# A change to a kernel

A Trainium2 kernel in Tile for eight cores. Each change is traced through the code before it is run; then its result is given, and at the end why.

## The inputs

From the reference program:

~~~python
D_MODEL = 1024
BATCH = 1
SEQ = 512
DEPTH = 1
DEC_BATCH = 1
DEC_SEQ = 1024
PAST_LEN = 128
MIX_WIDTH = D_MODEL
FNET_WIDTH = MIX_WIDTH // 2
FNET_GROUPS = 4
FNET_GROUP_DIM = FNET_WIDTH // FNET_GROUPS
HGRN_WIDTH = MIX_WIDTH - FNET_WIDTH
HGRN_HEADS = 4
HGRN_DK = 128
HGRN_DV = HGRN_WIDTH // HGRN_HEADS
QK_WIDTH = HGRN_HEADS * HGRN_DK
V_WIDTH = HGRN_HEADS * HGRN_DV
IN_WIDTH = FNET_WIDTH + 3 * QK_WIDTH + 2 * V_WIDTH
CHUNK = 64
N_EXPERTS = 16
EC_CAPACITY_FACTOR = 2
D_FF_EXPERT = 2 * D_MODEL
RMS_EPS = 1e-6
kernel_name = "fnet_hgrn2_expert_choice_hybrid_encoder"
_drawn_inputs = setup_float32
def setup_float32(seed: int = 0) -> dict:
    key = jax.random.key(0)
    ks = jax.random.split(key, 15)
    f32 = jnp.float32
    def dense(k, shape, fan_in):
        return jax.random.normal(k, shape, f32) * fan_in ** -0.5
    def gain(k, shape):
        return 1.0 + 0.02 * jax.random.normal(k, shape, f32)
    return {
        "x_prompt": jax.random.normal(ks[0], (BATCH, SEQ, D_MODEL), f32),
        "x_sample": jax.random.normal(ks[1], (DEC_BATCH, DEC_SEQ, D_MODEL), f32),
        "norm_mix": gain(ks[2], (DEPTH, D_MODEL)),
        "w_in": dense(ks[3], (DEPTH, D_MODEL, IN_WIDTH), D_MODEL),
        "w_fnet": dense(ks[4], (DEPTH, FNET_GROUPS, FNET_GROUP_DIM, FNET_GROUP_DIM), FNET_GROUP_DIM),
        "lb_fwd": 1.0 + 0.1 * jax.random.normal(ks[5], (DEPTH, QK_WIDTH), f32),
        "lb_bwd": 1.0 + 0.1 * jax.random.normal(ks[6], (DEPTH, QK_WIDTH), f32),
        "hgrn_out_norm": gain(ks[7], (DEPTH, HGRN_DV)),
        "w_out": dense(ks[8], (DEPTH, MIX_WIDTH, D_MODEL), MIX_WIDTH),
        "norm_ffn": gain(ks[9], (DEPTH, D_MODEL)),
        "w_router": dense(ks[10], (DEPTH, D_MODEL, N_EXPERTS), D_MODEL),
        "w_gate": dense(ks[11], (DEPTH, N_EXPERTS, D_MODEL, D_FF_EXPERT), D_MODEL),
        "w_up": dense(ks[12], (DEPTH, N_EXPERTS, D_MODEL, D_FF_EXPERT), D_MODEL),
        "w_down": dense(ks[13], (DEPTH, N_EXPERTS, D_FF_EXPERT, D_MODEL), D_FF_EXPERT),
        "norm_final": gain(ks[14], (D_MODEL,)),
    }
def setup_float32(seed=0):
    import zlib
    import numpy as np
    out = dict(_drawn_inputs(seed))
    spreads = {}
    factors = {'norm_mix': 3.246, 'hgrn_out_norm': 5.335, 'norm_ffn': 3.715, 'norm_final': 2.872}
    for name, (base, spread) in spreads.items():
        noise = np.random.default_rng([zlib.crc32(name.encode()), seed]).standard_normal(out[name].shape)
        drawn = base * np.exp(spread * noise) if base else spread * noise
        out[name] = __import__('jax').numpy.asarray(drawn.astype(out[name].dtype))
    for name, factor in factors.items():
        out[name] = (out[name] * factor).astype(out[name].dtype)
    return out
def setup_inputs():
    return {k: jnp.asarray(v).astype(jnp.bfloat16) for k, v in setup_float32(0).items()}
~~~

## The kernel

This version passes the check below. Parts that the changes do not touch are left out, as marked.

~~~python
import numpy as np
import concourse.bass as bass
import concourse.tile as tile
from concourse import mybir
from concourse.kernels.custom_comms.mesh import tile_mesh_allgather_device, tile_mesh_alltoall_device
F32 = mybir.dt.float32
F16 = mybir.dt.float16
BF16 = mybir.dt.bfloat16
ACT = mybir.ActivationFunctionType
ALU = mybir.AluOpType
AX = mybir.AxisListType
GROUPS = [list(range(8))]
D, KT = 1024, 8
NS, NP = 512, 256
NT = NS + NP
NCH = 6
DBG = None
def input_shard_spec():
    return {
        "x_prompt": (None, "hbm", None),
        "x_sample": (None, "hbm", None),
        "w_gate": (None, ("core_a", "core_b", "hbm"), None, None),
        "w_up": (None, ("core_a", "core_b", "hbm"), None, None),
        "w_down": (None, ("core_a", "core_b", "hbm"), None, None),
    }
# ... lines 26 to 39 left out
    def dft(n, rows):
        a = 2 * np.pi * (np.outer(np.arange(n), np.arange(n)) % n) / n
        m = np.stack([np.cos(a), -np.sin(a)], 1)
        return m.reshape(2, rows, 128, 2, n).transpose(0, 2, 1, 3, 4).reshape(2, 128, rows * 2 * n).astype(np.float16)
# ... lines 44 to 47 left out
def kernel(tc, ins, outs):
    nc = tc.nc
    v_, s_, g_, te, sy = nc.vector, nc.scalar, nc.gpsimd, nc.tensor, nc.sync
    def dbg(name, ap):
        if DBG is not None:
            t = nc.dram_tensor("dbg_" + name, list(ap.shape), ap.dtype, kind="Internal")
            sy.dma_start(out=t[:], in_=ap)
            DBG.append("dbg_" + name)
# ... lines 56 to 68 left out
    with es:
        cp = es.enter_context(tc.tile_pool(name="const", bufs=1))
        wp = es.enter_context(tc.tile_pool(name="w", bufs=8))
        ps = es.enter_context(tc.tile_pool(name="ps", bufs=2, space=bass.MemoryType.PSUM))
        def mm(shape, dt=F32):
            return ps.tile(shape, dt, name="mm", tag="mm", bufs=2)
        def tp(shape, dt=F16):
            return ps.tile(shape, dt, name="tp", tag="tp", bufs=2)
        def acc(shape, dt=F32):
            return ps.tile(shape, dt, name="acc", tag="acc", bufs=1)
        c16 = cp.tile([128, c16_np.shape[1]], F16, name="c16")
# ... lines 80 to 83 left out
        id32 = cp.tile([128, 128], F32, name="id32")
        eps = cp.tile([128, 1], F32, name="eps")
        v_.memset(eps[:], 1e-6)
        per = cp.tile([128, 2], F32, name="per")
        m01 = per[:, 0:2]
        nmv = cp.tile([128, 2, KT], BF16, name="nmv")
        nmf = cp.tile([128, 2, KT], F32, name="nmf")
        on_ = cp.tile([128, 1], BF16, name="on_")
        mo = cp.tile([128, 2], F32, name="mo")
        wr = cp.tile([128, KT, 16], BF16, name="wr")
        wrn = cp.tile([128, KT, 16], F16, name="wrn")
        nlb = cp.tile([128, D], BF16, name="nlb")
        x1s = cp.tile([128, D], F16, name="x1s")
        x1p = cp.tile([128, D], F16, name="x1p")
        def wtile(pool=None):
            return wp.tile([128, 4096], BF16, name="w", tag="w") if pool is None else pool.tile([128, 4096], BF16, name="w2", tag="w2")
        W = {}
        def keep_busy(n, pool=None):
            p = (pool or tp)([128, 512], F32)
            for _ in range(n):
                te.matmul(p[:], lhsT=ident, rhs=c16[:, 0:512], start=True, stop=True)
        def rsqrt(out, ms, P):
            s_.activation(out=out, in_=ms, func=ACT.Sqrt, bias=eps[0:P, 0:1])
            v_.reciprocal(out=out, in_=out)
        dmy = cp.tile([128, 8], F32, name="dmy")
        def warm(i, func, src):
            s_.activation(out=dmy[:, i:i + 1], in_=src, func=func, scale=0.0, bias=eps[:, 0:1])
        def load_w(e, which, q, pool=None):
            src = ins[which][0, e]
            t = wtile(pool)
            if which == "w_down":
                v = t[:].rearrange("p (k d) -> p k d", k=4)
                sap = src[q * 512:(q + 1) * 512, :].rearrange("(k p) d -> p k d", p=128)
            else:
                v = t[:].rearrange("p (k f) -> p k f", k=8)
                sap = src[:, q * 512:(q + 1) * 512].rearrange("(k p) f -> p k f", p=128)
            W[(e, which, q)] = v
            sy.dma_start(out=v, in_=sap)
        mix = ExitStack()
        mp = mix.enter_context(tc.tile_pool(name="mix", bufs=1))
        early = ExitStack()
        ep = early.enter_context(tc.tile_pool(name="early", bufs=1))
        xt = [ep.tile([128, D], BF16, name=f"x{i}") for i in range(6)]
        wsec = [ep.tile([128, KT, 128], BF16, name=f"ws{i}") for i in range(4)]
        wvg = ep.tile([128, KT, 256], BF16, name="wvg")
        wsrc = ins["w_in"][0].rearrange("(k p) (s c) -> p k s c", p=128, c=512)
        def load_x(i):
            sy.dma_start(out=xt[i][:], in_=ins["x_sample"][0, i * 128:(i + 1) * 128, :] if i < 4 else ins["x_prompt"][0, (i - 4) * 128:(i - 3) * 128, :])
        def load_sec(q, dst, eng):
            eng.dma_start(out=dst, in_=wsrc[:, :, q, bass.ds(hh * 128, 128)])
        wf = mp.tile([128, 128], BF16, name="wf")
        xos = mp.tile([128, D], BF16, name="xos")
        xop = mp.tile([128, D], BF16, name="xop")
# ... lines 137 to 176 left out
        E_ = mybir.EngineType
        man = ExitStack()
        man.enter_context(tc.manual_schedule(engines={E_.DVE, E_.Activation, E_.PE, E_.Pool}))
        warm(0, ACT.Sigmoid, eps[:, 0:1])
        cold = cp.tile([128, 512], F16, name="cold")
        v_.memset(cold[:], 0.0)
        mhalf = cp.tile([128, 4], F32, name="mhalf")
        v_.memset(mhalf[:], -0.5)
        A5 = mp.tile([128, NCH, 128], F16, name="A5")
        A6 = mp.tile([128, NCH, 128], F16, name="A6")
# ... lines 187 to 189 left out
        def warm_pe(n):
            for _ in range(n):
                te.matmul(pc[:], lhsT=cold[:, 0:128], rhs=cold[:], start=True, stop=True)
        warm_pe(6)
        identb = cp.tile([128, 128], BF16, name="identb")
        v_.tensor_copy(out=identb[:], in_=ident)
        v_.tensor_copy(out=nmf[:, 0, :], in_=nmv[:, 0, :])
        ss = ep.tile([128, 6], F32, name="ss")
        rs = ep.tile([128, 6], F32, name="rs")
        rsB = ep.tile([128, NT], F32, name="rsB")
        xT = ep.tile([128, KT, NT], F16, name="xT")
        def square(i, on_act):
            junk = ep.tile([128, D], BF16, name="junk", tag="junk", bufs=2)
            if on_act:
                s_.activation(out=junk[:], in_=xt[i][:], func=ACT.Square, scale=1.0 / 32, accum_out=ss[:, i:i + 1])
            else:
                v_.scalar_tensor_tensor(out=junk[:], in0=xt[i][:], scalar=1.0 / D, in1=xt[i][:], op0=ALU.mult, op1=ALU.mult, accum_out=ss[:, i:i + 1])
        def x_in(i):
            pt = (tp, tp, acc, mm, tp, tp)[i]([128, KT, 128], BF16)
            for k in range(KT):
                te.transpose(pt[:, k, :], xt[i][:, k * 128:(k + 1) * 128], identb[:])
            return pt
        def x_out(i, pt, on_act):
            (s_.copy if on_act else v_.tensor_copy)(out=xT[:, :, i * 128:(i + 1) * 128], in_=pt[:])
        def fold(w):
            g_.tensor_tensor(out=w.bitcast(F16), in0=w, in1=nmf[:, 0, :].rearrange("p (k o) -> p k o", o=1).to_broadcast([128, KT, 128]), op=ALU.mult)
        def spread(a, b):
            p = acc([128, b - a, 128], F32)
            for i in range(a, b):
                te.matmul(p[:, i - a, :], lhsT=rs[:, i:i + 1].to_broadcast([128, 128]), rhs=id32[:], start=True, stop=True)
            s_.copy(out=rsB[:, a * 128:b * 128], in_=p[:].rearrange("p a b -> p (a b)"))
        def inv_rms(a, b):
            g_.tensor_scalar(out=rs[:, a:b], in0=ss[:, a:b], scalar1=1e-6, scalar2=None, op0=ALU.add)
            g_.tensor_tensor(out=rs[:, a:b], in0=rs[:, a:b], in1=mhalf[:, 0:b - a], op=ALU.pow)
# ... lines 224 to 246 left out
        mark = cp.tile([1, 64], F32, name="mark")
        @contextmanager
        def sp_after(ap, hops=1):
            for h in range(hops):
                src = ap if h == 0 else mark[0:1, 16 * (h - 1):16 * h].bitcast(ap.dtype)[:, 0:ap.shape[1]]
                ins_ = sy.dma_start(out=mark[0:1, 16 * h:16 * (h + 1)].bitcast(ap.dtype)[:, 0:ap.shape[1]], in_=src)
            with tc.issue_after(ins_.ins):
                yield
        def proj_part(p, sec, a, b, k0=0, k1=KT):
            for k in range(k0, k1):
                te.matmul(p[:, a:b], lhsT=wsec[sec][:].bitcast(F16)[:, k, :], rhs=xT[:, k, a:b], start=(k == 0), stop=(k == KT - 1))
        def proj_T(sec):
            p = mm([128, NT])
            proj_part(p, sec, 0, 512)
            proj_part(p, sec, 512, 768)
            return p
        def scaled(p):
            z = ep.tile([128, NT], F32, name="z", tag="z", bufs=2)
            for a, b in ((0, 512), (512, 768)):
                v_.tensor_tensor(out=z[:, a:b], in0=p[:, a:b], in1=rsB[:, a:b], op=ALU.mult)
            return z
        ff = mp.tile([128, NT], F32, name="ff")
        fb = mp.tile([128, NT], F32, name="fb")
        KR = mp.tile([128, NT], F16, name="KR")
        KP = mp.tile([128, NT], F16, name="KP")
        QP = mp.tile([128, NT], F16, name="QP")
        QR = mp.tile([128, NT], F16, name="QR")
        q16 = mp.tile([128, NT], F16, name="q16")
        kd = mp.tile([128, NT], F16, name="kd")
        uT = mp.tile([128, NT], F16, name="uT")
        vt = mp.tile([128, NCH, 128], F16, name="vt")
        gate = mp.tile([128, NCH, 128], F32, name="gate")
        sg = mp.tile([128, NT], F32, name="sg")
        pre = mp.tile([128, 2, NCH], F32, name="pre")
        CW = mp.tile([128, 256], F16, name="CW")
        ab = mp.tile([128, NCH, 256], F16, name="ab")
        sendF = mp.tile([128, 8, 192], F16, name="sendF")
        recvX = mp.tile([128, 8, 512], F16, name="recvX")
        recvF = mp.tile([128, 8, 192], F16, name="recvF")
        recvS = mp.tile([128, 8, 128], F16, name="recvS")
        recvP = mp.tile([128, 8, 64], F16, name="recvP")
        affS = cp.tile([128, 8, 17], F32, name="affS")
        affP = cp.tile([128, 8, 17], F32, name="affP")
        h2d = nc.dram_tensor("h2d", [1536, D], F16, kind="Internal")
        h2dS, h2dP = h2d[0:1024, :], h2d[1024:1536, :]
        sF = sendF[:].rearrange("p (h j) n -> p h j n", j=2)
        orders = (((0, 1, 2, 3), (4, 5)), ((3, 2, 1, 0), (5, 4)))
        def vg(c0, n):
            p = (mm if n == 4 else tp)([128, n, 256], F32)
            for c in range(n):
                for k in range(KT):
                    te.matmul(p[:, c, :], lhsT=xT[:, k, (c0 + c) * 128:(c0 + c + 1) * 128], rhs=wvg[:].bitcast(F16)[:, k, :], start=(k == 0), stop=(k == KT - 1))
            return p
        def vt_out(p, c0, cs):
            for c in cs:
                s_.activation(out=vt[:, c0 + c, :], in_=p[:, c, 0:128], func=ACT.Copy, scale=rs[:, c0 + c:c0 + c + 1])
        def gate_sig(p, c0, cs):
            for c in cs:
                s_.activation(out=gate[:, c0 + c, :], in_=p[:, c, 128:256], func=ACT.Sigmoid, scale=rs[:, c0 + c:c0 + c + 1])
        def vg_act(p, c0, cs):
            vt_out(p, c0, cs)
            gate_sig(p, c0, cs)
        def vg_mul(p, c0, cs):
            for c in cs:
                v_.scalar_tensor_tensor(out=gate[:, c0 + c, :], in0=p[:, c, 128:256], scalar=rs[:, c0 + c:c0 + c + 1], in1=gate[:, c0 + c, :], op0=ALU.mult, op1=ALU.mult)
        def f_ab(c0):
            p = tp([128, 2, 256], F32)
            for c in range(2):
                te.matmul(p[:, c, :], lhsT=uT[:, (c0 + c) * 128:(c0 + c + 1) * 128], rhs=CW[:], start=True, stop=True)
            def out():
                for c in range(2):
                    s_.activation(out=ab[:, c0 + c, :], in_=p[:, c, :], func=ACT.Copy, scale=rs[:, c0 + c:c0 + c + 1])
            return out
        fill, post = [], []
        def f_evac():
            while post:
                post.pop(0)()
        def f_fill(n):
            for _ in range(min(n, len(fill))):
                fill.pop(0)()
        def f_dft(b):
            hold = {}
            steps = [(kt, cs) for kt in range(4 if b < 2 else 2) for cs in range(2)]
            def one(i, kt, cs):
                if i == 0:
                    hold["p"] = tp([128, 512], F32)
                p = hold["p"]
                rhs = (dS, dS2)[kt // 2][:, kt % 2, cs, b * 512:(b + 1) * 512] if b < 2 else dP[:, kt, cs, :]
                te.matmul(p[:], lhsT=ab[:, kt + (4 if b == 2 else 0), cs * 128:(cs + 1) * 128], rhs=rhs, start=(i == 0), stop=(i == len(steps) - 1))
                if i == len(steps) - 1:
                    post.append(lambda: evac(p))
            def evac(p):
                if True:
                    if b < 2:
                        s_.activation(out=sF[:, :, b, 0:128], in_=p[:].rearrange("p (h n) -> p h n", h=4), func=ACT.Copy, scale=float(1024 ** -0.5))
                    else:
                        for j in range(2):
                            s_.activation(out=sF[:, :, j, 128:192], in_=p[:, j * 256:(j + 1) * 256].rearrange("p (h n) -> p h n", h=4), func=ACT.Copy, scale=float(512 ** -0.5))
            for i, (kt, cs) in enumerate(steps):
                fill.append(lambda i=i, kt=kt, cs=cs: one(i, kt, cs))
        TFs, TBs, Kxs = [ff], [fb], []
        def vw(t, m):
            return t[:].rearrange("p (b s m) -> p b s m", s=2, m=m)
        def upd(t, side, T, m, eng):
            nb = NT // (2 * m)
            o = vw(t, m)[:, :, side, :]
            Tv = T[:].rearrange("p (b s) -> p b s", s=2)
            eng.tensor_tensor(out=o, in0=o, in1=Tv[:, :, 1 - side:2 - side].to_broadcast([128, nb, m]), op=ALU.mult)
        def decay(T, nm_, l, eng):
            T2 = mp.tile([128, NT // (2 << l)], F32, name=f"{nm_}{l}")
            Tv = T[l][:].rearrange("p (b s) -> p b s", s=2)
            eng.tensor_tensor(out=T2[:], in0=Tv[:, :, 0], in1=Tv[:, :, 1], op=ALU.mult)
            T.append(T2)
        ccs = ExitStack()
        cc = ccs.enter_context(tc.collective(replica_groups=GROUPS, shared_outs=[recvX[:], recvF[:], recvS[:], recvP[:], affS[:], affP[:], h2dS, h2dP], sems=8, stream="mix"))
        def send(i, dst, src, how, arrive):
            inc = cc.remote_dma_broadcast_einops(dst, src, remote_sem=cc.sems[i], **how)
            return lambda: cc.wait_inc(cc.sems[i], inc, acquire=[arrive])
        ALLG, A2A = {"repeat": "R p f -> S p R f"}, {"rearrange": "R p S f -> S p R f"}
        p = mm([128, NT])
        proj_part(p, 2, 0, 512)
        pt5 = x_in(5)
        x_out(4, pt4, True)
        x_out(5, pt5, False)
        spread(0, 4)
        proj_part(p, 2, 512, 768)
        spread(4, 6)
        p3 = mm([128, NT])
        proj_part(p3, 3, 0, 512)
        proj_part(p3, 3, 512, 768)
        pu = proj_T(0)
        p_cw = tp([128, 256], F32)
        te.matmul(p_cw[:, 0:128], lhsT=CCSC[:, 0:128], rhs=wf[:], start=True, stop=True)
        te.matmul(p_cw[:, 128:256], lhsT=CCSC[:, 128:256], rhs=wf[:], start=True, stop=True)
        pvs = vg(0, 4)
        for l in range(7):
            Kxs.append(mp.tile([128, NT], F16, name=f"Kx{l}"))
        def kx_f(l):
            s_.copy(out=vw(Kxs[l], 1 << l)[:, :, 0, :], in_=vw(KR, 1 << l)[:, :, 0, :])
        def kx_b(l):
            g_.tensor_copy(out=vw(Kxs[l], 1 << l)[:, :, 1, :], in_=vw(KP, 1 << l)[:, :, 1, :])
        z = scaled(p)
        s_.activation(out=ff[:], in_=z[:], func=ACT.Sigmoid)
        s_.activation(out=KR[:], in_=z[:], func=ACT.Sigmoid, scale=-1.0)
        kx_f(0)
        s_.activation(out=kd[:], in_=z[:], func=ACT.Sigmoid, scale=-1.0)
        for l in range(2):
            decay(TFs, "TF", l, v_)
        upd(KR, 0, TFs[0], 1, v_)
        kx_f(1)
        for l in range(2, 5):
            decay(TFs, "TF", l, v_)
        z = scaled(p3)
        upd(KR, 0, TFs[1], 2, v_)
        s_.activation(out=fb[:], in_=z[:], func=ACT.Sigmoid)
        s_.activation(out=KP[:], in_=z[:], func=ACT.Sigmoid, scale=-1.0)
        for l in range(5, 7):
            decay(TFs, "TF", l, v_)
        kx_f(2)
        decay(TBs, "TB", 0, v_)
        decay(TBs, "TB", 1, v_)
        pvp = pq = ab0 = ab2 = None
        for l in range(7):
            m = 1 << l
            kx_b(l)
            if l == 0:
                v_.tensor_tensor(out=kd[:], in0=kd[:], in1=KP[:], op=ALU.add)
                s_.copy(out=uT[:], in_=pu[:])
                s_.copy(out=CW[:], in_=p_cw[:])
                ab0 = f_ab(0)
                pq = acc([128, NT])
                proj_part(pq, 1, 0, 512)
                proj_part(pq, 1, 512, 768)
                ab2 = f_ab(2)
            if l >= 2:
                upd(KR, 0, TFs[l], m, v_)
                if l < 6:
                    kx_f(l + 1)
            upd(KP, 1, TBs[l], m, v_)
            if 1 <= l < 6:
                decay(TBs, "TB", l + 1, g_)
            if l == 3:
                vg_act(pvs, 0, (0,))
            if l == 4:
                vg_act(pvs, 0, (1,))
            if l == 5:
                vg_act(pvs, 0, (2, 3))
        z = scaled(pq)
        ab0()
        Kt, pts = [], []
        for d, Ks in ((0, KR), (1, KP)):
            pts.append(tp([128, 1024], F16))
            for c in range(NCH):
                te.transpose(pts[d][:, c * 128:(c + 1) * 128], Ks[:, c * 128:(c + 1) * 128], ident)
            Kt.append(mp.tile([128, NCH, 128], F16, name=f"Kt{d}"))
            if d == 0:
                ab2()
        pvp = vg(4, 2)
        s_.copy(out=Kt[0][:].rearrange("p a b -> p (a b)"), in_=pts[0][:, 0:768])
        v_.tensor_copy(out=Kt[1][:].rearrange("p a b -> p (a b)"), in_=pts[1][:, 0:768])
        s_.activation(out=sg[:], in_=z[:], func=ACT.Sigmoid)
        vg_mul(pvs, 0, (0, 1, 2, 3))
        v_.tensor_tensor(out=q16[:], in0=z[:], in1=sg[:], op=ALU.mult)
        v_.tensor_tensor(out=QP[:], in0=q16[:], in1=ff[:], op=ALU.mult)
        vt_out(pvp, 4, (0, 1))
        for d, (T, order) in enumerate(((TFs[7], orders[0]), (TBs[7], orders[1]))):
            for seq in order:
                g_.tensor_copy(out=pre[:, d, seq[0]:seq[0] + 1], in_=m01[:, 1 - d:2 - d])
                for n, c in list(enumerate(seq))[1:]:
                    g_.tensor_tensor(out=pre[:, d, c:c + 1], in0=pre[:, d, seq[n - 1]:seq[n - 1] + 1], in1=T[:, seq[n - 1]:seq[n - 1] + 1], op=ALU.mult)
        g_.tensor_tensor(out=QR[:], in0=q16[:], in1=fb[:], op=ALU.mult)
        for b in range(3):
            f_dft(b)
        St = {}
        xsend = mp.tile([128, 4, 128], F16, name="xsend")
        Us, first = [], {}
        for d in (1, 0):
            U = mm([128, NCH, 128]) if d == 0 else acc([128, NCH, 128])
            for c in range(NCH):
                te.matmul(U[:, c, :], lhsT=Kt[d][:, c, :], rhs=vt[:, c, :], start=True, stop=True)
            Us.insert(0, U)
        for ti, seq in enumerate(orders[1]):
            first[(1, ti)] = mp.tile([128, 128], F32, name=f"S1{seq[0]}")
            s_.copy(out=first[(1, ti)][:], in_=Us[1][:, seq[0], :])
        U0 = mp.tile([128, NCH, 128], F32, name="U0")
        s_.copy(out=U0[:], in_=Us[0][:])
        Us[0] = U0
        for ti, seq in enumerate(orders[0]):
            first[(0, ti)] = U0[:, seq[0], :]
        gate_sig(pvp, 4, (0, 1))
        warm(2, ACT.Sqrt, eps[:, 0:1])
        def s_chain(d):
            T = (TFs[7], TBs[7])[d]
            for ti, seq in enumerate(orders[d]):
                St[(d, seq[0])] = None
                prev = first[(d, ti)][:] if d else first[(d, ti)]
                for n, c in list(enumerate(seq))[1:]:
                    nxt = xsend[:, d * 2 + ti, :] if n == len(seq) - 1 else mp.tile([128, 128], F32, name=f"S{d}{c}")[:]
                    v_.scalar_tensor_tensor(out=nxt, in0=prev, scalar=T[:, c:c + 1], in1=Us[d][:, c, :], op0=ALU.mult, op1=ALU.add)
                    St[(d, c)] = prev
                    prev = nxt
        early.close()
        kqs = ExitStack()
        kq = kqs.enter_context(tc.tile_pool(name="rank", bufs=1, side="right"))
        md = mix.enter_context(tc.tile_pool(name="mid", bufs=1))
        sendS = md.tile([128, 8, 128], F16, name="sendS")
        sendP = md.tile([128, 8, 64], F16, name="sendP")
        Sin = md.tile([128, 512], F16, name="Sin")
        S16s = {}
        def s_in():
            g_.tensor_copy(out=Sin[:], in_=recvX[:, bass.ds(peer, 1), :].rearrange("p o f -> p (o f)"))
        def s_start(c):
            for d in range(2):
                S16 = S16s[(d, c)] = md.tile([128, 128], F16, name=f"S16{d}{c}")
                si = Sin[:, (d * 2 + c // 4) * 128:(d * 2 + c // 4 + 1) * 128]
                if St[(d, c)] is None:
                    s_.activation(out=S16[:], in_=si, func=ACT.Copy, scale=pre[:, d, c:c + 1])
                else:
                    v_.scalar_tensor_tensor(out=S16[:], in0=si, scalar=pre[:, d, c:c + 1], in1=St[(d, c)], op0=ALU.mult, op1=ALU.add)
        def states():
            for c in range(NCH):
                for d in range(2):
                    te.matmul(oacc[:, c, :], lhsT=(QP, QR)[d][:, c * 128:(c + 1) * 128], rhs=S16s[(d, c)][:], start=False, stop=(d == 1), skip_group_check=True)
        if True:
            def scores(lvl):
                p = mm([128, NCH, 128])
                for side, Q in ((0, QR), (1, QP)):
                    if lvl == 7:
                        if side:
                            for c in range(NCH):
                                te.matmul(p[:, c, :], lhsT=kd[:, c * 128:(c + 1) * 128], rhs=q16[:, c * 128:(c + 1) * 128], start=True, stop=True)
                        continue
                    m = 1 << lvl
                    nb = 64 // m
                    for c in range(NCH):
                        te.matmul(p[:, c, :].rearrange("p (b s m) -> p b s m", s=2, m=m)[:, :, side, :], lhsT=Kxs[lvl][:, c * 128:(c + 1) * 128],
                                  rhs=vw(Q, m)[:, c * nb:(c + 1) * nb, side, :], start=True, stop=True)
                return p
            def evac(p, lvl):
                if lvl in (5, 6):
                    A = (A5, A6)[lvl - 5]
                    m = 1 << lvl
                    for b in range(128 // m):
                        s_.copy(out=A[b * m:(b + 1) * m, :, (b ^ 1) * m:((b ^ 1) + 1) * m], in_=p[b * m:(b + 1) * m, :, (b ^ 1) * m:((b ^ 1) + 1) * m])
                else:
                    A = md.tile([128, NCH, 128], F16, name="A", tag="A", bufs=4)
                    s_.copy(out=A[:], in_=p[:])
                    v_.tensor_tensor(out=A[:], in0=A[:], in1=masks[:, lvl:lvl + 1, :].to_broadcast([128, NCH, 128]), op=ALU.mult)
                return A
            def apply(A, lvl):
                for c in range(NCH):
                    te.matmul(oacc[:, c, :], lhsT=A[:, c, :], rhs=vt[:, c, :], start=(lvl == 7 and c in (0, 4)), stop=False, skip_group_check=True)
            s_chain(1)
            vg_mul(pvp, 4, (0, 1))
            s_chain(0)
            got_x = send(0, recvX[:], xsend[:].rearrange("p a b -> p (a b)"), ALLG, recvX[:])
            p7 = scores(7)
            ab4 = f_ab(4)
            ab4()
            pend = []
            for l in range(7):
                p = scores(l)
                upd(QR, 0, TBs[l], 1 << l, v_ if l > 4 else g_)
                upd(QP, 1, TFs[l], 1 << l, v_)
                if l == 0:
                    pend.append((evac(p7, 7), 7))
                    oacc = acc([128, NCH, 128])
                if l == 5:
                    f_evac()
                pend.append((evac(p, l), l))
                f_evac()
                if l:
                    apply(*pend.pop(0))
                f_fill(1 if l else 4)
                if l == 4:
                    got_x()
                    s_in()
                if l >= 5:
                    for c in range(3 * l - 15, 3 * l - 12):
                        s_start(c)
            apply(*pend.pop(0))
            f_fill(2)
            apply(*pend.pop(0))
            states()
            f_fill(20)
        with sp_after(xsend[0:1, 1, 0:16]):
            load_w(0, "w_up", 0)
            load_w(0, "w_gate", 1)
        g_.tensor_scalar(out=mo[:], in0=m01, scalar1=on_[:, 0:1], scalar2=None, op0=ALU.mult)
        g_.tensor_copy(out=nmf[:, 1, :], in_=nmv[:, 1, :])
        g_.tensor_tensor(out=wrn[:], in0=wr[:], in1=nmf[:, 1, :].rearrange("p (k o) -> p k o", o=1).to_broadcast([128, KT, 16]), op=ALU.mult)
        yF = md.tile([128, 4, 256], F16, name="yF")
        def y_f():
            got_f()
            rv = recvF[:].rearrange("p (h j) f -> p h j f", j=2)
            v_.tensor_tensor(out=yF[:, :, 0:128], in0=rv[:, :, 0, 0:128], in1=rv[:, :, 1, 0:128], op=ALU.add)
            g_.tensor_tensor(out=yF[:, :, 128:192], in0=rv[:, :, 0, 128:192], in1=rv[:, :, 1, 128:192], op=ALU.add)
            g_.tensor_copy(out=yF[:, :, 192:256], in_=yF[:, :, 128:192])
        og = md.tile([128, NCH, 128], F32, name="og")
        oss = md.tile([128, NCH], F32, name="oss")
        y16 = md.tile([128, NCH, 128], F16, name="y16")
        rb = ExitStack()
        dp = rb.enter_context(tc.tile_pool(name="disp", bufs=1, side="right"))
        po = {}
        def norm_gate(part, c0, c1, between=None):
            osq = md.tile([128, c1 - c0, 128], F32, name=f"osq{part}")
            s_.activation(out=osq[:], in_=oacc[:, c0:c1, :], func=ACT.Square, scale=float(128 ** -0.5))
            v_.tensor_reduce(out=oss[:, c0:c1], in_=osq[:], axis=AX.X, op=ALU.add)
            v_.tensor_tensor(out=og[:, c0:c1], in0=oacc[:, c0:c1], in1=gate[:, c0:c1], op=ALU.mult)
            rsqrt(oss[:, c0:c1], oss[:, c0:c1], 128)
            if between:
                between()
            v_.tensor_tensor(out=y16[:, c0:c1], in0=og[:, c0:c1], in1=oss[:, c0:c1].rearrange("p (c o) -> p c o", o=1).to_broadcast([128, c1 - c0, 128]), op=ALU.mult)
        def send_y(part, c0, c1, snd, rcv):
            sv = snd[:].rearrange("p (h j) n -> p h j n", j=2)
            nc2 = (c1 - c0) // 2
            for g in range(2):
                pt = tp([128, nc2, 128])
                for c in range(nc2):
                    te.transpose(pt[:, c, :], y16[:, c0 + g * nc2 + c, :], ident)
                src_ = pt[:].rearrange("p c (a n) -> p (c a) n", n=128 >> part)
                for j in range(2):
                    if g == 0:
                        s_.activation(out=sv[:, 0:2, j, :], in_=src_, func=ACT.Copy, scale=mo[:, j:j + 1])
                    else:
                        v_.tensor_scalar(out=sv[:, 2:4, j, :], in0=src_, scalar1=mo[:, j:j + 1], scalar2=None, op0=ALU.mult)
            return send(2 + part, rcv[:], snd[:], A2A, rcv[:])
        def out_proj(isp, y, w0, first, halves=(0, 1), ns=(0, 1, 2, 3)):
            if isp not in po:
                po[isp] = mm([128, 2, 512])
            for half in halves:
                for n in ns:
                    te.matmul(po[isp][:, half, :], lhsT=y(n), rhs=w0[:, n, half * 512:(half + 1) * 512], start=first and n == 0, stop=not first and n == 3)
        sqh = [dp.tile([128, 2], F32, name=f"sqh{i}") for i in range(2)]
        ex_ = [dp.tile([128, 17], F32, name=f"ex{i}") for i in range(2)]
        sqs = [ex_[i][:, 16:17] for i in range(2)]
        def y_in(isp):
            t = md.tile([128, 4, 128], F16, name=f"yR{isp}")
            rv = (recvS, recvP)[isp][:].rearrange("p (h j) f -> p h j f", j=2)
            w_ = 128 >> isp
            eng = (v_, g_)[isp]
            eng.tensor_tensor(out=t[:, :, 0:w_], in0=rv[:, :, 0, :], in1=rv[:, :, 1, :], op=ALU.add)
            if isp:
                eng.tensor_copy(out=t[:, :, 64:128], in_=t[:, :, 0:64])
            return t
        def residual(isp, half):
            x1, xo = ((x1s, xos), (x1p, xop))[isp]
            hs = slice(half * 512, (half + 1) * 512)
            v_.tensor_tensor(out=x1[:, hs], in0=po[isp][:, half, :], in1=xo[:, hs], op=ALU.add)
        def res_sq(isp, half):
            x1 = (x1s, x1p)[isp]
            junk = dp.tile([128, 512], F16, name="junk2", tag="junk2", bufs=2)
            s_.activation(out=junk[:], in_=x1[:, half * 512:(half + 1) * 512], func=ACT.Square, scale=1.0 / 32, accum_out=sqh[isp][:, half:half + 1])
        def router_in(isp, q, st):
            x1 = (x1s, x1p)[isp]
            st["pt"] = tp([128, 4, 128])
            if q == 0:
                st["hT"] = dp.tile([128, KT, 128], F16, name=f"hT{isp}")
            for k in range(4 * q, 4 * q + 4):
                te.transpose(st["pt"][:, k - 4 * q, :], x1[:, k * 128:(k + 1) * 128], ident)
            if q == 0 or isp == 0:
                v_.tensor_copy(out=st["hT"][:, 4 * q:4 * q + 4, :], in_=st["pt"][:])
            else:
                s_.copy(out=st["hT"][:, 4:8, :], in_=st["pt"][:])
        def router_mm(isp, st):
            lg = tp([128, 16], F32) if isp else acc([128, 16])
            for k in range(KT):
                te.matmul(lg[:], lhsT=st["hT"][:, k, :], rhs=wrn[:, k, :], start=(k == 0), stop=(k == KT - 1))
            return lg
        nt = dp.tile([128, 2], F32, name="nt")
        def router_stat(isp):
            v_.scalar_tensor_tensor(out=nt[:, isp:isp + 1], in0=sqh[isp][:, 0:1], scalar=1e-6, in1=sqh[isp][:, 1:2], op0=ALU.add, op1=ALU.add)
            g_.tensor_tensor(out=sqs[isp], in0=nt[:, isp:isp + 1], in1=mhalf[:, 0:1], op=ALU.pow)
        def router_exp(isp, lg):
            sq = sqs[isp]
            mx = dp.tile([128, 1], F32, name=f"mx{isp}")
            ex = ex_[isp]
            sm = dp.tile([128, 1], F32, name=f"sm{isp}")
            v_.tensor_reduce(out=mx[:], in_=lg[:], axis=AX.X, op=ALU.max, negate=True)
            v_.tensor_tensor(out=mx[:], in0=mx[:], in1=sq, op=ALU.mult)
            s_.activation(out=ex[:, 0:16], in_=lg[:], func=ACT.Exp, bias=mx[:, 0:1], scale=sq, accum_out=sm[:])
            return ex, sm
        def router_out(ex, sm):
            v_.reciprocal(out=sm[:], in_=sm[:])
            v_.tensor_scalar(out=ex[:, 0:16], in0=ex[:, 0:16], scalar1=sm[:, 0:1], scalar2=None, op0=ALU.mult)
            return ex
        col = kq.tile([128, 12, 2], F32, name="col")
        tg = kq.tile([128, 12, 4], F16, name="tg")
        rw = kq.tile([128, 1536], F32, name="rows")
        mj = kq.tile([128, 1024], F16, name="mj")
        def rows(e, q0, n, pool, eng=None):
            p = pool([128, n, 128], F32)
            for q in range(n):
                te.matmul(p[:, q, :], lhsT=col[:, q0 + q, e:e + 1].to_broadcast([128, 128]), rhs=id32[:], start=True, stop=True)
            (v_.tensor_copy if eng else s_.copy)(out=rw[:, q0 * 128:(q0 + n) * 128], in_=p[:].rearrange("p a b -> p (a b)"))
        def compare(e, q0, nq, pool, order, hooks={}):
            end = q0 + nq
            rsum = kq.tile([128, nq], F32, name=f"rsum{e}{q0}")
            cnt = pool([128, nq], F32)
            te.matmul(cnt[:], lhsT=ident, rhs=base[:, q0:end], start=True, stop=False, skip_group_check=True)
            for n, (r, on_act) in enumerate(order):
                w = (end - r) * 128
                M = kq.tile([128, nq * 128], F16, name=f"M{nq}", tag=f"M{nq}", bufs=4)
                if on_act:
                    v_.tensor_scalar(out=M[:, 0:w], in0=rw[:, r * 128:end * 128], scalar1=col[:, r, e:e + 1], scalar2=None, op0=ALU.is_le)
                    s_.activation(out=mj[:, 0:w], in_=M[:, 0:w], func=ACT.Copy, accum_out=rsum[:, r - q0:r - q0 + 1])
                else:
                    v_.tensor_scalar(out=M[:, 0:w], in0=rw[:, r * 128:end * 128], scalar1=col[:, r, e:e + 1], scalar2=None, op0=ALU.is_le, op1=ALU.add, accum_out=rsum[:, r - q0:r - q0 + 1])
                for q in range(r + 1, end):
                    te.matmul(cnt[:, q - q0:q - q0 + 1], lhsT=M[:, (q - r) * 128:(q - r + 1) * 128], rhs=ones[:, 0:1], start=False, stop=False, skip_group_check=True)
                if n in hooks:
                    hooks[n]()
            return cnt, rsum
        ORDER_S = ((7, 0), (0, 1), (6, 0), (1, 1), (2, 1), (5, 0), (3, 1), (4, 0))
        toD = {"repeat": "R p f -> S R p f"}
        norm_gate(0, 0, 4, f_evac)
        got_f = send(1, recvF[:], sendF[:], A2A, recvF[:])
        assert not fill and not post
        keep_busy(7, mm)
        got_s = send_y(0, 0, 4, sendS, recvS)
        y_f()
        keep_busy(3, mm)
        out_proj(0, lambda n: yF[:, n, 0:128], wo[0], True)
        norm_gate(1, 4, 6)
        got_s()
        yS = y_in(0)
        got_p = send_y(1, 4, 6, sendP, recvP)
        warm(3, ACT.Exp, sendP[:, 7, 63:64])
        with sp_after(sendP[0:1, 7, 0:16]):
            load_w(0, "w_up", 1)
        out_proj(0, lambda n: yS[:, n, :], wo[1], False)
        for half in range(2):
            residual(0, half)
            res_sq(0, half)
        r0, r1 = {}, {}
        fP = lambda n: yF[:, n, 128:256]
        out_proj(1, fP, wo[0], True, (0,))
        router_in(0, 0, r0)
        out_proj(1, fP, wo[0], True, (1,), (0, 1))
        router_in(0, 1, r0)
        out_proj(1, fP, wo[0], True, (1,), (2, 3))
        lg0 = router_mm(0, r0)
        got_p()
        yP_ = y_in(1)
        router_stat(0)
        out_proj(1, lambda n: yP_[:, n, :], wo[1], False)
        exS = router_out(*router_exp(0, lg0))
        got_as = send(5, affS[:], exS[:], ALLG, affS[:])
        got_xs = send(4, h2dS.rearrange("(r p) f -> r p f", r=8), x1s[:], toD, h2dS)
        residual(1, 0)
        residual(1, 1)
        g_.tensor_copy(out=tg[:, :, 0], in_=tokid)
        got_as()
        g_.tensor_copy(out=col[:, 0:8], in_=affS[:, :, bass.ds(pidg * 2, 2)])
        rows(0, 4, 4, mm)
        rows(0, 0, 4, acc, v_)
        res_sq(1, 0)
        res_sq(1, 1)
        router_stat(1)
        router_in(1, 0, r1)
        router_in(1, 1, r1)
        g_.tensor_copy(out=tg[:, 0:8, 1:3], in_=col[:, 0:8])
        g_.tensor_copy(out=tg[:, 0:8, 3], in_=affS[:, :, 16])
        lg1 = router_mm(1, r1)
        late = []
        def exp_p():
            late.append(router_exp(1, lg1))
        def out_p():
            exP = router_out(*late.pop())
            got = send(7, affP[:], exP[:], ALLG, affP[:])
            late.append(send(6, h2dP.rearrange("(r p) f -> r p f", r=8), x1p[0:64, :], toD, h2dP))
            got()
            for b in range(2):
                pv = affP[b * 64:(b + 1) * 64, :, :].rearrange("p (i b) e -> p i b e", b=2)[:, :, b, :]
                g_.tensor_copy(out=col[b * 64:(b + 1) * 64, 8:12], in_=pv[:, :, bass.ds(pidg * 2, 2)])
# ... lines 762 to 767 left out
        for st in ("oS", "oP", "tail"):
            tc.hold_ready_signals(GROUPS, last.ins, stream=st)
        warm(4, ACT.Silu, kP0[1][:, 3:4])
        got_xs()
        late.pop()()
# ... lines 773 to 778 left out
        bp = es.enter_context(tc.tile_pool(name="moe", bufs=1))
        dq = kqs.enter_context(tc.tile_pool(name="disp2", bufs=1, side="right"))
        w2s = ExitStack()
        w2 = w2s.enter_context(tc.tile_pool(name="w2", bufs=8, side="right"))
        xe = [dq.tile([128, KT, 192], F16, name=f"xe{e}") for e in range(2)]
        gC = bp.tile([128, 3], F32, name="gC")
        SelT = dq.tile([128, 8, 2, 128], BF16, name="SelT")
        SelpT = dq.tile([128, 4, 128], BF16, name="SelpT")
        ownS = bp.tile([128, 8, 2, 128], BF16, name="ownS")
        ownP = bp.tile([128, 8, 64], BF16, name="ownP")
        he = [bp.tile([128, 16, 192], BF16, name=f"he{e}") for e in range(2)]
        dsp = ExitStack()
        kp = dsp.enter_context(tc.tile_pool(name="topk", bufs=1))
        Sel = kp.tile([128, 2, 8, 128], F16, name="Sel")
        Selp = kp.tile([128, 4, 2, 64], F16, name="Selp")
        def prefix(e, q0, nq, cap, pool, cnt, rsum):
            mask = kp.tile([128, nq], F16, name=f"mask{e}{q0}")
            v_.scalar_tensor_tensor(out=mask[:], in0=cnt[:], scalar=float(cap), in1=rsum[:], op0=ALU.subtract, op1=ALU.is_lt)
            sp = pool([128, nq], F32)
            te.matmul(sp[:], lhsT=tri, rhs=mask[:], start=True, stop=False, skip_group_check=True)
            for off in range(1, nq):
                te.matmul(sp[:, off:nq], lhsT=ones, rhs=mask[:, 0:nq - off], start=False, stop=(off == nq - 1), skip_group_check=True)
            off_ = kp.tile([128, nq], F32, name=f"off{e}{q0}")
            v_.tensor_scalar(out=off_[:], in0=mask[:], scalar1=-1000.0, scalar2=1000.0, op0=ALU.mult, op1=ALU.add)
            return sp, off_
        def slots(e, q0, nq, sp, off_):
            slot = kp.tile([128, nq], F32, name=f"slot{e}{q0}")
            v_.tensor_tensor(out=slot[:], in0=off_[:], in1=sp[:], op=ALU.add)
            return slot
        idx = [kp.tile([128, 2], mybir.dt.int32, name=f"idx{e}") for e in range(2)]
        tab = [kp.tile([128, 2, 4], F32, name=f"tab{e}") for e in range(2)]
        dg = [kp.tile([128, 2, 128], F16, name=f"dg{e}") for e in range(2)]
        xn = [kp.tile([128, D], F16, name="xns"), kp.tile([64, D], F16, name="xnp")]
        def gather_rows(e, g, slot, q0, nq, n, sel, pool):
            p = pool([128, 4], F32)
            for r in range(nq):
                (g_ if e == 0 and g == 0 and r in (5, 7) else v_).tensor_scalar(out=sel(r), in0=iota[:, 0:n], scalar1=slot[:, r:r + 1], scalar2=None, op0=ALU.is_equal)
                te.matmul(p[0:n, :], lhsT=sel(r), rhs=tg[:, q0 + r, :], start=(r == 0), stop=(r == nq - 1))
            v_.tensor_copy(out=idx[e][0:n, g:g + 1], in_=p[0:n, 0:1])
            g_.indirect_dma_start(out=xn[g][:], out_offset=None, in_=h2d[:, :], in_offset=bass.IndirectOffsetOnAxis(ap=idx[e][0:n, g:g + 1], axis=0))
            v_.tensor_copy(out=tab[e][0:n, g, :], in_=p[0:n, :])
            v_.tensor_scalar(out=dg[e][0:n, g, 0:n], in0=ident[0:n, 0:n], scalar1=tab[e][0:n, g, 3:4], scalar2=None, op0=ALU.mult)
            if g == 0:
                v_.tensor_copy(out=gC[:, e:e + 1], in_=tab[e][:, 0, 1 + e:2 + e])
        def nm(k0, k1, n):
            return nmf[:, 1, k0:k1].rearrange("p (k o) -> p k o", o=1).to_broadcast([128, k1 - k0, n])
        def take(e, g, n, a):
            p = mm([128, KT, n]) if g == 0 else tp([128, KT, n], F32)
            for k in range(KT):
                te.matmul(p[:, k, :], lhsT=xn[g][:, k * 128:(k + 1) * 128], rhs=dg[e][0:n, g, 0:n], start=True, stop=True)
            k1 = 4 if g == 0 else 8
            v_.tensor_tensor(out=xe[e][:, 0:k1, a:a + n], in0=p[:, 0:k1], in1=nm(0, k1, n), op=ALU.mult)
            for k in range(k1, KT):
                s_.activation(out=xe[e][:, k, a:a + n], in_=p[:, k], func=ACT.Copy, scale=nmf[:, 1, k:k + 1])
        def select(e, kS=None, kP=None):
            if kS is None:
                rows(e, 4, 4, mm)
                rows(e, 0, 4, mm)
                kS = compare(e, 0, 8, acc, ORDER_S, {3: lambda: rows(e, 8, 4, tp)})
                kP = compare(e, 8, 4, tp, ((8, 1), (10, 0), (9, 0), (11, 0)))
            fS = prefix(e, 0, 8, 128, acc, *kS)
            fP = prefix(e, 8, 4, 64, tp, *kP)
            gather_rows(e, 0, slots(e, 0, 8, *fS), 0, 8, 128, lambda r: Sel[:, e, r, :], acc)
            gather_rows(e, 1, slots(e, 8, 4, *fP), 8, 4, 64, lambda r: Selp[:, r, e, :], tp)
        def back(e):
            pt = tp([128, 8, 128])
            for r in range(8):
                te.transpose(pt[:, r, :], Sel[:, e, r, :], ident)
            s_.copy(out=SelT[:, :, e, :], in_=pt[:])
        def taken(e):
            take(e, 0, 128, 0)
            take(e, 1, 64, 128)
        def gate_up(e, f2):
            p = mm([128, 2, 2, 256])
            for ff2 in range(2):
                f = f2 * 2 + ff2
                for gi, nm_ in enumerate(("w_gate", "w_up")):
                    wt = W[(e, nm_, f // 4)]
                    for k in range(KT):
                        te.matmul(p[:, ff2, gi, 0:192], lhsT=wt[:, k, (f % 4) * 128:(f % 4 + 1) * 128], rhs=xe[e][:, k, :], start=(k == 0), stop=(k == KT - 1))
            sg = dq.tile([128, 2, 192], F32, name="sgm", tag="sgm", bufs=2)
            s_.activation(out=sg[:], in_=p[:, :, 0, 0:192], func=ACT.Silu)
            v_.tensor_tensor(out=he[e][:, f2 * 2:f2 * 2 + 2, :], in0=p[:, :, 1, 0:192], in1=sg[:], op=ALU.mult)
            return sg
# ... lines 863 to 905 left out
        kqs.close()
        warm(5, ACT.Sqrt, sg[:, 0, 0:1])
        tl = es.enter_context(tc.tile_pool(name="tail", bufs=1, side="right"))
        def wd(e, f):
            return W[(e, "w_down", f // 4)][:, f % 4, :]
        yPT = tl.tile([128, KT, 2, 64], BF16, name="yPT")
        x2 = {64: tl.tile([64, D], F16, name="x2p"), 128: tl.tile([128, D], F16, name="x2s")}
        x2n = {64: tl.tile([64, D], F16, name="x2np"), 128: tl.tile([128, D], F16, name="x2ns")}
        x1_ = {64: x1p[0:64, :], 128: x1s[:]}
        ssq = {64: tl.tile([64, 8], F32, name="ssp"), 128: tl.tile([128, 8], F32, name="sss")}
        cuts = (0, 256, 512, 768, 896, 1024)
        R = {}
        pieces = {(64, n): tl.tile([128, 8, 512], BF16, name=f"rcvp{n}") for n in range(2)}
        pieces.update({(128, n): tl.tile([128, 8, 2 * (cuts[n + 1] - cuts[n])], BF16, name=f"rcvs{n}") for n in range(5)})
        xall = tl.tile([128, 8, D], F16, name="xall")
        rall = tl.tile([128, 8, 1], F32, name="rall")
        falls = [tl.tile([128, 8, 512], BF16, name=f"fall{c}") for c in range(2)]
# ... lines 923 to 932 left out
        def gather(kind, n, src):
            dst = R[(kind, n)]
            inc = fin.remote_dma_broadcast_einops(dst, src, remote_sem=lane[(kind, n)], repeat="R p f -> S p R f")
            return lambda: fin.wait_inc(lane[(kind, n)], inc, acquire=[dst])
        def settle(P, a, b, n):
# ... lines 938 to 947 left out
            junk = tl.tile([128, w], F16, name=f"junk{P}_{w}", tag=f"junk{P}_{w}", bufs=1)
            s_.activation(out=junk[0:P, :], in_=x2[P][:, a:b], func=ACT.Square, scale=1.0 / 32, accum_out=ssq[P][:, n:n + 1])
            v_.tensor_tensor(out=x2n[P][:, a:b], in0=x2[P][:, a:b], in1=nlb[0:P, a:b], op=ALU.mult)
        def rstd(P, n):
            sq = tl.tile([P, 1], F32, name=f"fsq{P}")
            v_.tensor_reduce(out=sq[:], in_=ssq[P][:, 0:n], axis=AX.X, op=ALU.add)
            rsqrt(sq[:], sq[:], P)
            return sq
        def finish_p():
            sq = rstd(64, 2)
            fo = tl.tile([64, D], BF16, name="fo")
            got = []
            for c in range(2):
                cs = slice(c * 512, (c + 1) * 512)
                v_.tensor_scalar(out=fo[:, cs], in0=x2n[64][:, cs], scalar1=sq[:, 0:1], scalar2=None, op0=ALU.mult)
                got.append(gather("f", c, fo[:, cs]))
            for g in got:
                g()
            return falls
        def store_p(falls):
            dst = outs[0][0].rearrange("(j h p) d -> p h j d", j=2, h=4)
            for c in range(2):
                fv = falls[c][0:64].rearrange("p (h j) d -> p h j d", j=2)
                for j in range(2):
                    sy.dma_start(out=dst[:, :, j, c * 512:(c + 1) * 512], in_=fv[:, :, j, :])
        def down_s(c, between=None):
            a, b = cuts[c:c + 2]
            w = b - a
            y = tl.tile([128, 2, w], BF16, name=f"y{w}", tag=f"y{w}", bufs=2)
# ... lines 977 to 989 left out
        def down_p(h, e):
            p = tp([128, 4, 64], F32)
            for k in range(4 * h, 4 * h + 4):
                for f in range(16):
                    te.matmul(p[:, k - 4 * h, :], lhsT=wd(e, f)[:, k * 128:(k + 1) * 128], rhs=he[e][:, f, 128:192], start=(f == 0), stop=(f == 15))
            v_.tensor_copy(out=yPT[:, 4 * h:4 * h + 4, e, :], in_=p[:])
        def send_p(h):
            pt = acc([128, 4, 128], BF16)
            for k in range(4):
                te.transpose(pt[:, k, :], yPT[:, 4 * h + k].rearrange("p e c -> p (e c)"), identb[:])
            y = tl.tile([128, 512], BF16, name="yP", tag="yP", bufs=2)
            s_.activation(out=y[:], in_=pt[:].rearrange("p a b -> p (a b)"), func=ACT.Copy, scale=gC[:, 2:3])
            gather(64, h, y[:])()
        with tc.manual_schedule(engines={E_.DVE, E_.Activation, E_.PE}):
            def settled(c):
                a, b = cuts[c:c + 2]
                settle(128, a, b, c)
                gather("x", c, x2n[128][:, a:b])()
# ... lines 1008 to 1036 left out
~~~

## The check

Each version is built for the chip and then run in the instruction-level simulator with its race detector on. The run must end, and the outputs must be finite and agree with the reference within bounds. A version can fail by a data race, a semaphore race, a deadlock, NaN or inf, wrong values, a read of memory that it has not written, or a refusal by the build. The simulator fills memory that was never written with NaN and refuses most reads of bytes that still belong to an earlier tile. Tile gives a tile its slot at its first write; tiles of one tag take their slots in the order in which the code first writes them, while other ready work may be reordered; a deadlock over slots is found when the kernel is built.

## Change 1, to the kernel above

~~~diff
--- before.py
+++ after.py
@@ -474,7 +474,6 @@
         for ti, seq in enumerate(orders[0]):
             first[(0, ti)] = U0[:, seq[0], :]
         gate_sig(pvp, 4, (0, 1))
-        warm(2, ACT.Sqrt, eps[:, 0:1])
         def s_chain(d):
             T = (TFs[7], TBs[7])[d]
             for ti, seq in enumerate(orders[d]):
@@ -542,7 +541,6 @@
             got_x = send(0, recvX[:], xsend[:].rearrange("p a b -> p (a b)"), ALLG, recvX[:])
             p7 = scores(7)
             ab4 = f_ab(4)
-            ab4()
             pend = []
             for l in range(7):
                 p = scores(l)
@@ -554,6 +552,9 @@
                 if l == 5:
                     f_evac()
                 pend.append((evac(p, l), l))
+                if l == 0:
+                    ab4()
+                    warm(2, ACT.Sqrt, eps[:, 0:1])
                 f_evac()
                 if l:
                     apply(*pend.pop(0))
~~~

### Trace

1. The diff, hunk by hunk.
   - Hunk 1 removes `warm(2, ACT.Sqrt, eps[:, 0:1])` after `gate_sig(pvp, 4, (0, 1))`. It touches `dmy[:, 2:3]` and the ACT table order.
   - Hunk 2 removes `ab4()` after `ab4 = f_ab(4)`. It touches a `tp` tile, `ab[:, 4:6]` and `rs[:, 4:6]`.
   - Hunk 3 adds `ab4()` and then the warm at l == 0, after both evacuations have been appended.

2. The warm. It reads `eps` (const, memset at the start) and writes `dmy[:, 2:3]`, which no printed line reads. Between its old and new places ACT runs only copies: `s_.copy` in `evac`, and `func=ACT.Copy` in `ab4`. The Trainium skill's ScalarE page states that cheap functions such as copy sit in every table set. The last Sigmoid, `gate_sig(pvp, ...)`, still precedes it, and the first real Sqrt is in `norm_gate`. This part closes.

3. ACT order, old and new. `manual_schedule` includes Activation, so program order holds.
   - Old: `ab4` (two copies), copy of p7 into A, copy of p0 into A.
   - New: copy of p7, copy of p0, `ab4`, warm.
   - PE in both: `scores(7)`, `f_ab(4)`, `scores(0)`, four fill matmuls, `scores(1)`.

4. Do the `mm` slots (2) lock? Writes in order are pvs, U (d=0), p7, p0, p1. U is freed by `s_.copy(out=U0[:], in_=Us[0][:])`, and pvs by `vg_mul(pvs, ...)`. Then p1 needs p7 freed, which is the first ACT copy and now comes earlier than before. No cycle.

5. Do the `tp` slots (2) lock? Writes in order are pts[0], pts[1], pvp, the `f_ab(4)` tile, dft0, dft1, dft2.
   - `f_ab(4)` takes a pts slot, freed by the Kt copies.
   - dft0 starts in `f_fill(4)` at l=0 with pvp freed by `vg_mul(pvp, 4, (0, 1))`. That is on DVE ahead of `s_chain(0)` and does not depend on `ab4`.
   - dft0 has 8 steps: 4 at l=0, then l=1 to 4. dft1 starts at l=5, by which time `ab4` has run.
   No cycle in PSUM. `oacc` in `acc` follows U (d=1), whose last readers are in `s_chain(1)`, so it is unaffected.

6. Is `ab[:, 4:6]` written before it is read? Only b == 2 uses `ab[:, kt + 4]`. Its steps are fill entries 16 to 19, drained by `f_fill(20)`. That closes.

7. What does `ab4` read in SBUF? `scale=rs[:, c0 + c:c0 + c + 1]`, with `rs = ep.tile([128, 6], F32, name="rs")`. Pool `ep` belongs to `early`, and `early.close()` stands above. Right after it, `md = mix.enter_context(tc.tile_pool(name="mid", bufs=1))` is opened and can take the space that `early` gave up. So `rs` is read after its pool is closed, by `vg_mul(pvp, ...)` on DVE and by `ab4` on ACT. Which md writes come first?

8. First writes to `md`. `sendS`, `sendP`, `Sin` and the S16 tiles are written later (l=4, l=5, `send_y`). The first write is in `evac(p7, 7)`: `A = md.tile([128, NCH, 128], F16, name="A", tag="A", bufs=4)` followed by `s_.copy(out=A[:], in_=p[:])`. In the old code every printed late reader of `rs` stood before that copy: `vg_mul` before it in the trace with no need of A, and `ab4` directly before it on ACT. In the new code `ab4` stands after two such copies on the same ACT queue.

9. Consequence. A tile's release depends on all its accessors, so the bytes of `rs` are given up only after `ab4`. If A needs the space of `early`, the first copy waits for a release that waits for `ab4`, which is queued behind that copy on in-order ACT. That is a cycle over slots, found at build. Were the release not to count the late reader, A could overwrite `rs` first instead, and the read would meet another tile's bytes.

10. Does A really need those bytes? In tile() order, `ep` starts with xt (12 KiB), wsec (8 KiB) and wvg (4 KiB) before ss and rs. In md, sendS, sendP and Sin take 4 KiB and A's four slots 6 KiB. A tile-by-tile overlay in that order would put A over xt, whose readers are finished. If md's region waits for the whole of `ep`, the cycle is certain. Lines 137 to 176 and 187 to 189, left out, may add tiles, so the layout cannot be formed.

11. Weighing. PSUM slots, the table load and `ab` all close. The one open fault is the late reader of `rs` now behind the first md writes on one in-order engine. Its likely form is a slot deadlock at build, and a read of overwritten bytes is second. A pass remains possible if A lands only on finished tiles. The forecast is a deadlock.

Verdict before the run: it deadlocks (chance of passing: 36 in 100).

### Result

The version deadlocked.

~~~text
concourse.bass_interp.DeadlockException: Deadlock detected!
Tile mm_678 (needed by I-679, InstMatmult from kernel.py::521) is waiting for a slot of tag 'mm' (without tag= or offset=, a tile's tag is its name) of pool 'ps' (bufs=2); all of that tag's slots are held by mm_638, mm_648.
If the tiles on a line above must be live at the same time, raise bufs= for their tag or give some of them another tag.
Core 0, ins I-613, BassTilePoolBoundary (release boundary of pool early) from kernel.py::487 deadlocked waiting for instruction I-671, InstActivation from kernel.py::318 to complete in instruction I-613
Core 0, ins I-613, BassTilePoolBoundary (release boundary of pool early) from kernel.py::487 deadlocked waiting for instruction I-670, InstActivation from kernel.py::318 to complete in instruction I-613
Core 0, ins I-614, BassTilePoolBoundary (alloc boundary of pool rank) from kernel.py::489 deadlocked waiting for instruction I-613, BassTilePoolBoundary (release boundary of pool early) from kernel.py::487 to complete in instruction I-614
Core 0, ins I-617, BassTilePoolBoundary (alloc boundary of pool mid) from kernel.py::490 deadlocked waiting for instruction I-613, BassTilePoolBoundary (release boundary of pool early) from kernel.py::487 to complete in instruction I-617
Core 0, ins I-664, InstTensorCopy from kernel.py::532 deadlocked waiting for instruction I-617, BassTilePoolBoundary (alloc boundary of pool mid) from kernel.py::490 to complete in instruction I-664
Core 0, ins I-665, InstTensorTensor from kernel.py::533 deadlocked waiting for instruction I-617, BassTilePoolBoundary (alloc boundary of pool mid) from kernel.py::490 to complete in instruction I-665
Core 0, ins I-665, InstTensorTensor from kernel.py::533 deadlocked waiting for instruction I-664, InstTensorCopy from kernel.py::532 to complete in instruction I-665
[cut]
~~~

## Trying a fix

Steps 7 to 9 found it: I-670 and I-671 (line 318) are the `ab4` reads of `rs`; I-613 waits for them, I-617 for I-613, and the copy I-664 (line 532), ahead of them on ACT, for I-617. Moving `rs` to `mp` frees both late readers, `vg_mul` included.

~~~diff
--- before.py
+++ after.py
@@ -196,5 +196,5 @@
         v_.tensor_copy(out=nmf[:, 0, :], in_=nmv[:, 0, :])
         ss = ep.tile([128, 6], F32, name="ss")
-        rs = ep.tile([128, 6], F32, name="rs")
+        rs = mp.tile([128, 6], F32, name="rs")
         rsB = ep.tile([128, NT], F32, name="rsB")
         xT = ep.tile([128, KT, NT], F16, name="xT")
~~~

The release of `early` no longer counts `ab4`, so pool `mid` opens and both copies run; then `p1` gets the slot of `p7`. The other operands of `ab4` lie in `mp` or PSUM, and dft1 takes its `tp` slot only at l = 5. The new risk is space: 24 bytes per partition before padding stay live beside `mid`, `rank` and `disp`. Their total cannot be formed from the printed lines, but the addition is small. Chance of passing: 90 in 100.

The patched version passed the check.

The run confirms that `rs` in `mp` lets `early` be released before `ab4()`, and that the added bytes fit. The patch cures the fault and keeps every line of change 1. It gives up only that `rs` stays live until `mix` closes. The same edit covers `vg_mul(pvp, 4, (0, 1))`; no other late reader of `early` is printed. The patched version was not run on a chip.

## Why change 1 failed

The deciding rule comes from the boundary lines of the message: by default, pools hand over whole. Before the change, `ab4()` stood ahead of both `evac` copies in the manual order of Activation, so its reads of `rs` came before the first `md` write. The wait for an `mm` slot is a consequence; raising `bufs=` would leave the boundary cycle.

On a chip. The build stops while the instructions are being ordered, so no program exists and nothing reaches a chip.

The trace in hindsight. Steps 7 to 9 decided it. The result settles two doubts. The late reader is counted in the release, so step 9's overwrite alternative does not arise. Step 10's tile-by-tile overlay onto `xt` is not how the space passes: the allocation of `mid` waits for the release of all of `early`, so the unseen tiles did not matter. Step 10 was the guess that kept the odds open.

To carry over. When an instruction on a manually scheduled engine is moved later, look for operands in a pool that is closed before its new place. Then check that nothing it must follow, by the order of its own engine or through another engine, writes a pool whose allocation boundary waits for that close.
